# A change to a kernel

A Trainium2 kernel in raw Bass for eight cores. Each change is traced through the code before it is run; then its result is given, and at the end why.

## The inputs

From the reference program:

~~~python
D_MODEL = 2048
BATCH = 4
SEQ = 2048
DEPTH = 1
DEC_BATCH = 128
DEC_SEQ = 1
PAST_LEN = 16384
MIX_WIDTH = D_MODEL
RET_HEADS = 4
RET_HEAD_DIM = (MIX_WIDTH // 2) // RET_HEADS
RET_WIDTH = RET_HEADS * RET_HEAD_DIM
MLSTM_HEADS = 4
MLSTM_HEAD_DIM = (MIX_WIDTH // 2) // MLSTM_HEADS
MLSTM_WIDTH = MLSTM_HEADS * MLSTM_HEAD_DIM
D_FF = 4 * D_MODEL
PLE_DIM = 256
CHUNK = 128
ROPE_BASE = 10000.0
LN_EPS = 1e-5
GN_EPS = 1e-6
DEEPNORM_ALPHA = (2 * DEPTH) ** 0.25
DEEPNORM_BETA = (8 * DEPTH) ** -0.25
IN_COLS = 4 * RET_WIDTH + 4 * MLSTM_WIDTH + 2 * MLSTM_HEADS
SPLITS = tuple(int(s) for s in np.cumsum([RET_WIDTH] * 4 + [MLSTM_WIDTH] * 4 + [MLSTM_HEADS]))
F32 = jnp.float32
def setup_inputs(seed: int = 0) -> dict:
    key = jax.random.key(seed)
    ks = jax.random.split(key, 24)
    nrm = jax.random.normal
    H, Dh = MLSTM_HEADS, MLSTM_HEAD_DIM
    f_bias = jnp.broadcast_to(jnp.linspace(3.0, 6.0, H, dtype=F32), (DEPTH, H)) + 0.1 * nrm(ks[20], (DEPTH, H))
    i_bias = 0.1 * nrm(ks[21], (DEPTH, H))
    return {
        'x_prompt': nrm(ks[0], (BATCH, SEQ, D_MODEL), F32),
        'x_sample': nrm(ks[1], (DEC_BATCH, DEC_SEQ, D_MODEL), F32),
        'state_ret': 0.5 * nrm(ks[2], (DEPTH, DEC_BATCH, RET_HEADS, RET_HEAD_DIM, RET_HEAD_DIM), F32),
        'state_mlstm_C': 0.5 * nrm(ks[3], (DEPTH, DEC_BATCH, H, Dh, Dh), F32),
        'state_mlstm_n': 0.5 * nrm(ks[4], (DEPTH, DEC_BATCH, H, Dh), F32),
        'state_mlstm_m': jax.random.uniform(ks[5], (DEPTH, DEC_BATCH, H), F32, 0.0, 3.0),
        'p_prompt': nrm(ks[6], (DEPTH, BATCH, SEQ, PLE_DIM), F32),
        'p_sample': nrm(ks[7], (DEPTH, DEC_BATCH, DEC_SEQ, PLE_DIM), F32),
        'w_in': nrm(ks[8], (DEPTH, D_MODEL, IN_COLS), F32) * D_MODEL ** -0.5,
        'b_gate': jnp.concatenate([i_bias, f_bias], axis=-1),
        'ret_gn_w': 1.0 + 0.02 * nrm(ks[9], (DEPTH, RET_WIDTH), F32),
        'mlstm_gn_w': 1.0 + 0.02 * nrm(ks[10], (DEPTH, MLSTM_WIDTH), F32),
        'w_out': nrm(ks[11], (DEPTH, MIX_WIDTH, D_MODEL), F32) * MIX_WIDTH ** -0.5 * DEEPNORM_BETA,
        'ln1_g': 1.0 + 0.02 * nrm(ks[12], (DEPTH, D_MODEL), F32),
        'ln1_b': 0.02 * nrm(ks[13], (DEPTH, D_MODEL), F32),
        'w_ff1': nrm(ks[14], (DEPTH, D_MODEL, D_FF), F32) * D_MODEL ** -0.5,
        'w_ff2': nrm(ks[15], (DEPTH, D_FF, D_MODEL), F32) * D_FF ** -0.5 * DEEPNORM_BETA,
        'w_pe': nrm(ks[16], (DEPTH, PLE_DIM, D_MODEL), F32) * PLE_DIM ** -0.5 * DEEPNORM_BETA,
        'w_pe_gate': nrm(ks[17], (DEPTH, D_MODEL, D_MODEL), F32) * D_MODEL ** -0.5,
        'ln2_g': 1.0 + 0.02 * nrm(ks[18], (DEPTH, D_MODEL), F32),
        'ln2_b': 0.02 * nrm(ks[19], (DEPTH, D_MODEL), F32),
    }
~~~

## The kernel

This version passes the check below. Parts that the changes do not touch are left out, as marked.

~~~python
import numpy as np
import concourse.bass as bass
import concourse.mybir as mybir
from concourse.bass_utils import run_bass_kernel_spmd
F32 = mybir.dt.float32
BF16 = mybir.dt.bfloat16
AF = mybir.ActivationFunctionType
ALU = mybir.AluOpType
AX = mybir.AxisListType
NCORES = 8
D = 2048
TOK = 1040
ALPHA = 2.0 ** 0.25
GN_EPS = 1e-6
LN_EPS = 1e-5
G = [1.0 - 2.0 ** (-5.0 - h) for h in range(4)]
class Lane:
    def __init__(self, e, sem):
        self.e, self.sem, self.n, self.seen = e, sem, 0, {}
    def wait_ge(self, sem, v):
        if v > self.seen.get(sem.name, 0):
            self.seen[sem.name] = v
            self.e.wait_ge(sem, v)
    def step(self, ins):
        self.n += 1
        ins.then_inc(self.sem, 1)
    def settle(self):
        self.wait_ge(self.sem, self.n)
class Room:
# ... lines 30 to 32 left out
    def at(self, o, shape, dtype):
        n = 1
        for s in shape[1:]:
            n *= s
        esz = 4 if dtype == F32 else 2
        assert o % 4 == 0 and o + n * esz <= self.cap, (o, n * esz, self.cap)
        v = self.t[0:shape[0], o // 2:o // 2 + n * esz // 2]
        if dtype == F32:
            v = v.bitcast(F32)
        if len(shape) == 3:
            v = v.rearrange("p (a b) -> p a b", a=shape[1])
        elif len(shape) == 4:
            v = v.rearrange("p (a b c) -> p a b c", a=shape[1], b=shape[2])
        self.off = o + (n * esz + 31) // 32 * 32
        return v
    def new(self, shape, dtype):
        return self.at(self.off, shape, dtype)
# ... lines 50 to 53 left out
PRE_G, OWN_G, LATE_G, PG_G, FF1_G, FF2_G = {}, {}, {}, {}, {}, {}
# ... lines 55 to 67 left out
            yield a, j
# ... lines 69 to 78 stand in the diff
        for tt in range(8):
            PRE_G[hh, tt] = g; g += 1
    for hh in range(8):
# ... lines 82 to 88 left out
    for step in LATE:
# ... lines 90 to 94 left out
    for cb in range(1, 8):
        for tt in range(9):
            PG_G[cb, tt] = g; g += 1
    for fs in range(8):
# ... lines 99 to 105 stand in the diff
        for k in range(11 + st):
            M_USE["gate", st, k] = u; u += 1
# ... lines 108 to 128 left out
def build_program():
    nc = bass.Bass("TRN2", target_bir_lowering=False)
    def din(name, shape):
        return nc.dram_tensor(name, list(shape), F32, kind="ExternalInput").ap()
    def dout(name, shape):
        return nc.dram_tensor(name, list(shape), F32, kind="ExternalOutput").ap()
    xT_pre = din("xT_pre", [4, 128, 16, 256]); xT_own = din("xT_own", [4, 128, 16, 256]); xT_smp = din("xT_smp", [128, 16, 16])
    x_own = din("x_own", [1024, D]); x_smp = din("x_smp", [16, D]); pT = din("pT", [128, 2, TOK])
# ... lines 137 to 141 left out
    ln_d = din("ln_all", [4, D]); lncol_d = din("ln1_col", [128, 32])
# ... lines 143 to 146 left out
    y_own = dout("y_own", [1024, D]); y_smp = dout("y_smp", [16, D])
# ... lines 148 to 151 left out
    DB = [nc.alloc_psum_tensor("d%d" % i, [128, 512], F32) for i in range(3)]
# ... lines 153 to 155 left out
    SB = nc.alloc_psum_tensor("sb", [128, 512], F32)
    XB = nc.alloc_psum_tensor("xb", [128, 512], F32)
    MBb = MB[:].bitcast(BF16)
    R = Room(nc, 212736)
    SQ = R.new([128, 6, 128], F32)
    IDF, TRI, NEGM, SEL127, ONES, NEGMT = (SQ[:, i, :] for i in range(6))
# ... lines 162 to 170 left out
    LNC = R.new([128, 32], F32)
    MS0 = R.new([16, 4], F32)
# ... lines 173 to 178 stand in the diff
    XTP = R.at(mix0, [128, 16, 1024], BF16)
    R.off = mix0 + 33280
    xt0 = R.off
    XT = R.new([128, 16, TOK], BF16)
    wr0 = R.off
    WR = R.new([128, 4, 16, 256], BF16)
    rot0 = R.off
    ROT = [R.new([128, 512], F32) for _ in range(4)]
    R.off = rot0 + 16384
    qk0 = R.off
    QT, KT = [None, None], [None, None]
# ... lines 190 to 192 left out
    si0 = R.off
    SINIT = [R.at(si0 + 2080 * z, [128, 2, 260], F32) for z in (0, 1, 2, 3, 5, 6, 7, 4)]
    TMPA = R.at(si0 + 8 * 2080, [128, 4, 128], F32)
    sbf0 = R.off
    SBF = [R.new([128, 2, 260], BF16) for _ in range(2)]
    SNB = [R.new([128, 2, 256], BF16) for _ in range(2)]
    cs0 = R.off
# ... lines 200 to 203 left out
    R.off = cs0 + 12288
    ve0 = R.off
    VEXT = R.new([128, 8, 260], BF16)
    VX8 = [R.new([16, 260], BF16) for _ in range(2)]
    GATE = R.new([128, 8, 256], BF16)
    GT8 = [R.new([16, 256], BF16) for _ in range(2)]
    sst0 = R.off
# ... lines 211 to 229 left out
    SD = R.new([128, 8, 4], F32)
# ... lines 231 to 245 left out
    s_mt, s_dw, s_iw, s_emt, s_den, s_t0, s_t1, s_t2, s_d2 = (SMP[:, i * 4:(i + 1) * 4] for i in range(9))
# ... lines 247 to 253 stand in the diff
    PT = R.at(ms0 + 8192, [128, 2, TOK], BF16)
    SIG = [R.at(ms0 + 12352, [128, 512], F32), R.at(ve0 + 8192, [128, 512], F32)]
    WPEA = R.at(ms0 + 14400, [128, 2, 512], BF16)
    WPEB = R.at(xt0 + 16384, [128, 2, 1536], BF16)
    HT = R.at(xt0 + 16384, [128, 8, TOK], BF16)
    W1 = [R.at(rot0 + i * 4096, [128, 16, 128], BF16) for i in range(4)]
    W2 = [R.at(wr0 + i * 8192, [128, 8, 512], BF16) for i in range(4)]
    def sem(n):
        return nc.alloc_semaphore(n)
# ... lines 263 to 267 left out
    d_full = sem("d_full"); d_free = [sem("d_free%d" % i) for i in range(3)]
# ... lines 269 to 271 left out
    s_full = sem("s_full"); s_free = sem("s_free")
# ... lines 273 to 275 left out
    vones = sem("vones")
# ... lines 277 to 280 left out
    n_dve = sem("n_dve"); bn_dve = sem("bn_dve"); s2_pool = sem("s2_pool"); y2_pool = sem("y2_pool")
    qm_dve = sem("qm_dve"); ksd_dve = sem("ksd_dve"); kmb_pool = sem("kmb_pool"); snb_act = sem("snb_act")
    sbn_dve = sem("sbn_dve"); ss2_pool = sem("ss2_pool"); sy2_pool = sem("sy2_pool")
# ... lines 284 to 286 left out
    v_self = sem("v_self"); a_self = sem("a_self"); g_self = sem("g_self"); pe_self = sem("pe_self"); sp_self = sem("sp_self")
# ... lines 288 to 296 stand in the diff
    def free_of(g):
        return d_free[g % 3], g // 3
    def freed(g):
        return d_free[g % 3], g // 3 + 1
# ... lines 301 to 304 left out
    def tensor_program(e):
# ... lines 306 to 334 left out
        def acc(n):
# ... lines 336 to 338 left out
            pe.wait_ge(*freed(PRE_G[hh, tt]))
# ... lines 340 to 343 left out
            for j, bank in ((0, OB), (1, SB)):
# ... lines 345 to 351 stand in the diff
            g = PRE_G[hh, tt]
# ... lines 353 to 361 left out
            ins.then_inc(d_full, 1)
# ... lines 363 to 366 left out
        def dense(hh, i):
            kind, b, ct, half = own_half(i)
            if i == 0 and hh >= 4:
                for z in range(2):
# ... lines 371 to 375 left out
                    ins.then_inc(d_full, 1)
            g = OWN_G[hh, kind, b, ct]
            bank = DB[g % 3]
# ... lines 379 to 383 left out
            if kind == "v":
                pe.wait_ge(wr_in[2], 16 * (5 + hh))
# ... lines 386 to 392 stand in the diff
                if b < 2:
                    for dt in range(half * 8, half * 8 + 8):
                        ins = e.matmul(bank[:, :], WR[:, s, dt, ct * 128:(ct + 1) * 128], XT[:, dt, b * 512:(b + 1) * 512], start=(dt == 0), stop=(dt == 15))
# ... lines 396 to 399 left out
            if half == 1:
                ins.then_inc(d_full, 1)
# ... lines 402 to 432 left out
        def attend(a, i):
            p = a % 2
            ret = a < 4
# ... lines 436 to 477 left out
            else:
# ... lines 479 to 490 left out
                if not ret:
                    for j in range(2):
                        ins = e.matmul(OB[:, 300 + j:301 + j], KTOK[n % 3][:, j * 128:(j + 1) * 128], VEXT[:, c, 256:257], start=True, stop=True)
                ins.then_inc(o_full, 1)
                pe.wait_ge(s_free, 3 * n + 2)
                for j in range(2):
                    ins = e.matmul(SB[:, j * 256:(j + 1) * 256], KTOK[n % 3][:, j * 128:(j + 1) * 128], VEXT[:, c, 0:256], start=True, stop=True)
                ins.then_inc(s_full, 1)
# ... lines 499 to 532 stand in the diff
                pe.wait_ge(w2_in[s], 16 * ((cb - 1) // 4 + 1))
# ... lines 534 to 543 stand in the diff
                hh, i = divmod(t, NHALF)
# ... lines 545 to 547 left out
            else:
                for what, x, y in LATE[t - 8 * NHALF]:
# ... lines 550 to 557 left out
        for cb in range(1, 8):
            for tt in range(9):
                gated(cb, tt)
        for fs in range(8):
            for fl in range(8):
                ft = fs * 8 + fl
                pe.wait_ge(w1_in[ft % 4], 16 * (ft // 4 + 1))
                for tb, t0, n in ((2, 1024, 16), (0, 0, 512), (1, 512, 512)):
                    g = FF1_G[fs, fl, tb]
                    pe.wait_ge(*free_of(g))
# ... lines 568 to 582 stand in the diff
        v.wait_ge(const_in, 16 * 7)
        v.wait_ge(constp_in, 16 * 2)
        def gates(st, k):
            u = M_USE["gate", st, k]
            v.wait_ge(m_full, u + 1)
            if k == 0:
# ... lines 589 to 592 left out
                if st:
                    v.step(e.tensor_tensor(IG[0:16, 8, :], MB[0:16, 64:68], BG[0:16, 0:4], ALU.add))
                    e.tensor_tensor(SP[0:16, 8, :], MB[0:16, 68:72], BG[0:16, 4:8], ALU.add).then_inc(gate_sp, 1)
# ... lines 596 to 745 left out
        def sample_state(a, b):
# ... lines 747 to 753 left out
            scal = G[a] if a < 4 else IWB[:, b, a - 4:a - 3]
# ... lines 755 to 760 left out
        def attend(a, i):
            ret = a < 4
# ... lines 763 to 798 left out
            else:
                st = SINIT[a][:, :, 0:256]
                v.wait_ge(o_full, n + 1)
                v.wait_ge(s2_pool, n - 1)
# ... lines 803 to 808 stand in the diff
                v.step(e.bn_stats(BNS[n % 2][:], OB[:, 0:256]))
                v.settle()
                if not ret:
# ... lines 812 to 865 stand in the diff
                dense(hh, i)
                if hh == 0 and i in GATE_OWN:
                    gates(1, GATE_OWN.index(i))
# ... lines 869 to 875 stand in the diff
                        out(x, y)
                    elif what == "turn":
# ... lines 878 to 882 left out
        for cb in range(1, 8):
# ... lines 884 to 893 stand in the diff
                for tb, t0, n in ((2, 1024, 16), (0, 0, 512), (1, 512, 512)):
# ... lines 895 to 928 stand in the diff
        def gates(st, k):
            if k == 1:
                a_.wait_ge(m_free, M_USE["gate", st, 0] + 1)
                if st:
                    a_.step(e.activation(SP[0:16, 8, :], SP[0:16, 8, :], AF.Exp, scale=-1.0))
                a_.step(e.activation(SP[:, 0:8, :], SP[:, 0:8, :], AF.Exp, scale=-1.0))
# ... lines 935 to 938 left out
                e.activation(SP[:, 0:8, :], SP[:, 0:8, :], AF.Ln, bias=1.0).then_inc(gate_ln, 1)
# ... lines 940 to 951 left out
        for n in range(64):
# ... lines 953 to 956 left out
            if hh >= 4:
                ps = DB[g % 3]
# ... lines 959 to 962 left out
        def dense(hh, i):
            kind, b, ct, half = own_half(i)
            p = hh % 2
            if i == 0 and hh >= 4:
# ... lines 967 to 970 left out
                for z in range(2):
                    g = OWN_G[hh, "iw", z, 0]
                    a_.wait_ge(d_full, g + 1)
                    e.copy(IWROW[:, z * 512:(z + 1) * 512], DB[g % 3][:, :]).then_inc(freed(g)[0], 1)
            if half == 0:
                return
# ... lines 977 to 992 stand in the diff
                if kind == "q" and b < 2:
                    a_.wait_ge(qts_dve, 4 * (hh - 4) + 2 * b + ct + 1)
                for c2 in ((ct,) if b < 2 else (0, 1)):
                    src = ps[:, 0:512] if b < 2 else ps[:, c2 * 16:c2 * 16 + 16]
                    dst = (QT if kind == "q" else KT)[p][:, c2, b * 512:b * 512 + w]
                    ins = e.copy(dst, src) if kind == "q" else e.mul(dst, src, 0.0625)
                ins.then_inc(freed(g)[0], 1)
# ... lines 1000 to 1015 left out
        def attend(a, i):
            ret = a < 4
# ... lines 1018 to 1034 left out
            elif k == 1:
                a_.wait_ge(t_full, T_USE["tk", a, c] + 1)
                a_.wait_ge(s_full, 3 * (n - 2))
                e.mul(KTOK[n % 3][:], TB[:, 0:256], KDEC[:, a:a + 1] if ret else SWT[:, c, a - 4:a - 3]).then_inc(t_free, 1)
            elif k == 2:
                sample_bf(a, 2 * c + 1)
            else:
                if c > 0:
                    put_mix(a, c - 1)
                if c < 7:
                    a_.wait_ge(s_free, 3 * n + 3)
                    if not ret:
# ... lines 1047 to 1067 stand in the diff
            g = PG_G[cb, tt]
# ... lines 1069 to 1075 stand in the diff
                dense(hh, i)
                if hh == 0 and i in GATE_OWN:
                    gates(1, GATE_OWN.index(i))
# ... lines 1079 to 1085 stand in the diff
                        turn_x1(x, y)
                    elif what == "pg":
# ... lines 1088 to 1090 left out
        for cb in range(1, 8):
            for tt in range(9):
                gated(cb, tt)
            if cb == 3:
                a_.wait_ge(ln_in, 32)
                e.mul(LNB[:], LNB[:], ALPHA).then_inc(ln_act, 1)
        k = 0
        for fs in range(8):
            for fl in range(8):
                for tb, t0, n in ((2, 1024, 16), (0, 0, 512), (1, 512, 512)):
                    g = FF1_G[fs, fl, tb]
                    if k == 0:
                        a_.wait_ge(pg_pool, 72)
                    a_.wait_ge(ht_dve, k - 1)
# ... lines 1105 to 1116 stand in the diff
            e.dma_start(out=WR[:, s], in_=w_in[hh, q]).then_inc(wr_in[s], 16)
        def load_wo(cb, z):
            e.dma_start(out=WO[cb][:, 4 * z:4 * z + 4, :], in_=w_out[cb][:, 4 * z:4 * z + 4, :]).then_inc(wo_in[cb], 16)
# ... lines 1120 to 1127 left out
        load_w(1, 1, 2)
# ... lines 1129 to 1134 stand in the diff
                s = 2 * ((hh + 1) % 2)
                gp.wait_ge(d_full, PRE_G[hh - 1, 7] + 1)
# ... lines 1137 to 1142 left out
            if tt == 4 and 1 <= hh <= 4:
                e.dma_start(out=XT[:, :, (hh - 1) * 256:hh * 256], in_=xT_own[hh - 1]).then_inc(xo_in[hh - 1], 16)
            if tt == 4 and hh == 5:
                e.dma_start(out=XT[:, :, 1024:1040], in_=xT_smp).then_inc(xo_in[4], 16)
# ... lines 1147 to 1157 left out
        def dense(hh, i):
# ... lines 1159 to 1177 left out
            dst = (QT if kind == "q" else KT)[hh % 2]
# ... lines 1179 to 1202 left out
        def attend(a, i):
            ret = a < 4
# ... lines 1205 to 1209 left out
            if i == 36:
                S = SC1[0][0:16, :]
# ... lines 1212 to 1230 left out
            if k == 3:
                S = SC1[n % 2]
# ... lines 1233 to 1236 left out
                e.tensor_tensor(S[:, 0:1], S[:, 3:4], NHF, ALU.pow).then_inc(s2_pool, 1)
        def rstd(tt, k):
            np_ = np_of(tt)
            V = LNV[tt]
            gp.wait_ge(lbn_dve, k + 1)
            gp.step(e.tensor_tensor(V[0:np_, 0:1], LNA[tt][0:np_, 1:2], EPSL[0:np_, :], ALU.add))
# ... lines 1243 to 1255 stand in the diff
                load_wo(2 + z // 4, z % 4)
            if z == 28:
                gp.wait_ge(t_free, T_USE["turn", 7, 8] + 1)
                e.dma_start(out=WPG[0][:], in_=w_pg[0]).then_inc(wpg0_in, 16)
# ... lines 1260 to 1274 stand in the diff
                dense(*divmod(t, NHALF))
# ... lines 1276 to 1282 stand in the diff
            for a, j in slots(t):
                attend(a, j)
        for cb in range(1, 8):
            for tt in range(9):
                if tt == 2 and cb > 1:
                    s = (cb - 2) % 4
                    gp.wait_ge(d_full, PG_G[cb - 1, 8] + 1)
                    if cb < 5:
                        e.dma_start(out=WPG[1 + s][:], in_=w_pg[cb + 3]).then_inc(w2_in[s], 16)
# ... lines 1292 to 1294 left out
                    else:
                        e.dma_start(out=W2[s][:], in_=w_ff2[0, s]).then_inc(w2_in[s], 16)
                gated(cb, tt)
# ... lines 1298 to 1306 stand in the diff
                if ft + 4 < 64:
                    gp.wait_ge(d_full, FF1_G[fs, fl, 1] + 1)
# ... lines 1309 to 1331 stand in the diff
                         (BG, bass.AP(bg_d.tensor, 0, [[0, 128], [1, 8]]))):
            e.dma_start(out=out, in_=in_).then_inc(const_in, 16)
        e.dma_start(out=CSP[:], in_=cs_pre).then_inc(csp_in, 16)
        def load_state(n):
            a, b = divmod(n, 16)
            src = (st_ret if a < 4 else st_C)[b, a % 4].rearrange("(j p) w -> p j w", p=128)
            if n >= 4:
                sp.wait_ge(sst_out[n % 4], 16 * (n // 4))
                sp.wait_ge(snb_act, n - 3)
            e.dma_start(out=SST[n % 4][:], in_=src).then_inc(sst_in[n % 4], 16)
        def store_state(n):
            a, b = divmod(n, 16)
            dst = (o_retS_s if a < 4 else o_C_s)[b, a % 4].rearrange("(j p) w -> p j w", p=128)
            sp.wait_ge(s_free, 3 * (n // 2) + n % 2 + 1)
            e.dma_start(out=dst, in_=SST[n % 4][:]).then_inc(sst_out[n % 4], 16)
        def load_n(h):
# ... lines 1348 to 1357 stand in the diff
        sp.wait_ge(kpre_pool, 64)
        e.dma_start(out=CS[:], in_=cs_own).then_inc(cso_in, 16)
        sp.wait_ge(mp_dve, 1)
        e.dma_start(out=o_m_p, in_=MCH[0:1, 8, :]).then_inc(m_out, 16)
        sp.wait_ge(ms_dve, 1)
        e.dma_start(out=o_m_s, in_=s_mt).then_inc(m_out, 16)
        for n in range(128):
# ... lines 1365 to 1374 left out
            if b == 15:
                h = a % 4
                dst = (o_retS_p if a < 4 else o_C_p)[h].rearrange("(j p) w -> p j w", p=128)
# ... lines 1378 to 1396 left out
            if n == 118:
                sp.wait_ge(d_full, LAST_OWN + 1)
                load_x(3)
                load_x(4)
        sp.wait_ge(m_free, M_USE["sc", 7, 7] + 1)
        sp.wait_ge(qm_dve, 8)
        load_x(5)
        sp.wait_ge(o_full, 64)
        sp.wait_ge(x_full, 128)
        load_x(6)
        for i in range(4):
# ... lines 1408 to 1431 stand in the diff
        sp.wait_ge(m_out, 32)
# ... lines 1433 to 1524 left out
    R = res.results
# ... lines 1526 to 1540 left out
~~~

## The check

Each version is built for the chip and then run in the instruction-level simulator with its race detector on. The run must end, and the outputs must be finite and agree with the reference within bounds. A version can fail by a data race, a semaphore race, a deadlock, NaN or inf, wrong values, a read of memory that it has not written, or a refusal by the build. The simulator fills memory that was never written with NaN and refuses most reads of bytes that still belong to an earlier tile.

## Change 1, to the kernel above

~~~diff
--- before.py
+++ after.py
@@ -69,10 +69,12 @@
 LATE = [[({"o": "out", "t": "turn", "p": "pg"}[x[0]], int(x[1]), int(x[2])) for x in st.split() if x != "-"] for st in (
     "o00, o01, -, o10, o11, o02, o12, o20, o21, o03, o13, o22, o23, o30 t00, o31 t01, o32 t02, o33 t03, "
     "o40 t10, o41 t11, o42 t12, o43 t13, t20, o50 t21, o51 t22, o52 t23, o53 t30, o60 t31, o61 t32, "
-    "o62 t33, o63 t40, o70 t41, o71 t42, o72 t43, o73 t50, o80 t51, o81 t52, o82 t53, o83 t60, p00 t61, "
-    "p01 t62, p02 t63, p03 t70, p04 t71, p05 t72, p06 t73, p07 t80, t81, t82, t83, p08, ").strip(", ").split(", ")]
+    "o62 t33, o63 t40, o70 t41, o71 t42, o72 t43, o73 t50, o80 t51, p00 t52, p01 t53, p02 t60, p03 t61, "
+    "p04 t62, p05 t63, t70 t71, t72 t73, p06 t80, p07, p08, ").strip(", ").split(", ")]
 def ff2_at(fs, i):
-    return (i // 9, i % 9) if fs < 7 else (i % 4, i // 4)
+    if fs == 7:
+        return (i % 4, i // 4)
+    return (0, 8) if i == 0 else ((i - 1) // 8, (i - 1) % 8)
 def _tables():
     g = 0
     for hh in range(8):
@@ -99,7 +101,7 @@
         for fl in range(8):
             for tb in (2, 0, 1):
                 FF1_G[fs, fl, tb] = g; g += 1
-        for i in range(36):
+        for i in range(33):
             FF2_G[(fs,) + ff2_at(fs, i)] = g; g += 1
     u = 0
     for st in range(2):
@@ -173,6 +175,8 @@
     LST = [R.new([128, 4, 6], F32) for _ in range(9)]
     LNA = [R.new([128, 2], F32) for _ in range(9)]
     LNV = [R.new([128, 4], F32) for _ in range(9)]
+    LSTQ = R.new([128, 6], F32)
+    LNVQ = R.new([128, 4], F32)
     mix0 = R.off
     MIXT = R.new([128, 16, TOK], BF16)
     X1T = MIXT
@@ -247,7 +251,10 @@
     DG = R.new([16, 16, 4], F32)
     IWB = R.new([128, 16, 4], F32)
     WO = [R.at(o, [128, 16, 512], BF16) for o in (wr0, rot0, wr0 + 16384, xt0 + 16384)]
-    X1 = [R.at(o, [128, D], F32) for o in (qk0, si0, cs0 + 4096, xt0, xt0 + 8192, qk0 + 8320, sbf0, sst0, ve0)]
+    X1 = [R.at(o, [128, D], F32) for o in (qk0, si0, cs0 + 4096, xt0, xt0 + 8192, qk0 + 8320, sbf0, sst0)]
+    XSZ = R.at(ve0, [128, 1536], F32)
+    XS, LNGQ, LNBQ = (R.at(ve0 + 2048 * i, [128, 512], F32)[0:112, :] for i in range(3))
+    TMPS = R.at(ve0 + 6144, [128, 4, 4, 16], F32)
     LNG = R.at(si0 + 5 * 2080, [128, D], F32)
     WPG = [R.at(o, [128, 16, 256], BF16) for o in (ms0, wr0, wr0 + 8192, wr0 + 16384, wr0 + 24576)]
     LNB = R.at(ms0, [128, D], F32)
@@ -288,9 +295,9 @@
     wo_in = [sem("wo_in%d" % i) for i in range(4)]; x1_in = [sem("x1_in%d" % i) for i in range(9)]
     ln_in = sem("ln_in"); ln_act = sem("ln_act")
     lbn_dve = sem("lbn_dve"); lrs_pool = sem("lrs_pool"); lnm_dve = sem("lnm_dve"); lxn_act = sem("lxn_act")
-    lg_dve = sem("lg_dve"); lb_pool = sem("lb_pool"); lbl_dve = sem("lbl_dve")
+    lg_dve = sem("lg_dve"); lb_pool = sem("lb_pool"); lbl_dve = sem("lbl_dve"); xs_zero = sem("xs_zero"); lnq_in = sem("lnq_in")
     pt_in = sem("pt_in"); wpg0_in = sem("wpg0_in"); wpe_in = sem("wpe_in"); w1_in = [sem("w1_in%d" % i) for i in range(4)]; w2_in = [sem("w2_in%d" % i) for i in range(4)]
-    sig_act = sem("sig_act"); pg_pool = sem("pg_pool")
+    sig_act = sem("sig_act"); x1s_dve = sem("x1s_dve"); pg_pool = sem("pg_pool")
     ht_dve = sem("ht_dve"); y_out = [sem("y_out%d" % i) for i in range(9)]
     def np_of(tt):
         return 128 if tt < 8 else 16
@@ -345,7 +352,7 @@
                 ins = e.matmul(bank[:, 0:257], KTOK[n % 3][:, j * 128:(j + 1) * 128], VEXT[:, tt, 0:257], start=(tt == 0), stop=(tt == 7))
                 if tt == 7:
                     ins.then_inc(acc_full, 1)
-        pe.wait_ge(vones, 1)
+        pe.wait_ge(vones, 2)
         for n in range(64):
             hh, tt = divmod(n, 8)
             s = 2 * (hh % 2)
@@ -386,7 +393,12 @@
                 pe.wait_ge(wr_in[3], 16 * (5 + hh))
                 np_ = np_of(b)
                 for dt in range(half * 8, half * 8 + 8):
-                    ins = e.matmul(bank[0:np_, :], XT[:, dt, b * 128:b * 128 + np_], WR[:, 2:4, dt, :], start=(dt == 0), stop=(dt == 15))
+                    if b < 8:
+                        ins = e.matmul(DB[g % 3][:, :], XT[:, dt, b * 128:b * 128 + 128], WR[:, 2:4, dt, :], start=(dt == 0), stop=(dt == 15))
+                        continue
+                    for z in range(4):
+                        w = WR[:, 2 + z // 2, dt, z % 2 * 128:z % 2 * 128 + 128]
+                        ins = e.matmul(DB[g % 3][32 * z:32 * z + 16, 0:128], XT[:, dt, 1024:1040], w, start=(dt == 0), stop=(dt == 15))
             else:
                 s = 0 if kind == "q" else 1
                 pe.wait_ge(wr_in[s], 16 * (5 + hh))
@@ -499,34 +511,43 @@
                 if c > 0:
                     turn_out(a, c - 1)
         def out(tt, cb):
-            np_ = np_of(tt)
             g = LATE_G["out", tt, cb]
             pe.wait_ge(*free_of(g))
             pe.wait_ge(t_free, T_USE["turn", 7, tt] + 1)
-            pe.wait_ge(wo_in[cb], 16 * 4)
+            for z in (cb,) if tt < 8 else range(4):
+                pe.wait_ge(wo_in[z], 16 * 4)
             for et in range(16):
-                ins = e.matmul(DB[g % 3][0:np_, :], MIXT[:, et, tt * 128:tt * 128 + np_], WO[cb][:, et, :], start=(et == 0), stop=(et == 15))
+                if tt < 8:
+                    ins = e.matmul(DB[g % 3][:, :], MIXT[:, et, tt * 128:tt * 128 + 128], WO[cb][:, et, :], start=(et == 0), stop=(et == 15))
+                    continue
+                for z in range(4):
+                    ins = e.matmul(DB[g % 3][32 * z:32 * z + 16, :], MIXT[:, et, 1024:1040], WO[z][:, et, :], start=(et == 0), stop=(et == 15))
             ins.then_inc(d_full, 1)
         def turn_x1(tt, q4):
-            np_ = np_of(tt)
             g = LATE_G["turn", tt, q4]
             pe.wait_ge(*free_of(g))
             pe.wait_ge(lxn_act, tt + 1)
             for q in range(4):
                 dt = q4 * 4 + q
-                ins = e.transpose(DB[g % 3][:, q * 128:q * 128 + np_], X1[tt][0:np_, dt * 128:(dt + 1) * 128], IDF[0:np_, 0:np_])
+                if tt < 8:
+                    ins = e.transpose(DB[g % 3][:, q * 128:q * 128 + 128], X1[tt][:, dt * 128:(dt + 1) * 128], IDF)
+                else:
+                    ins = e.transpose(DB[g % 3][:, q * 128:q * 128 + 112], XS[:, q * 128:(q + 1) * 128], IDF[0:112, 0:112])
             ins.then_inc(d_full, 1)
         def gated(cb, tt):
             np_ = np_of(tt)
             g = PG_G[cb, tt]
-            bank = DB[g % 3]
+            p0 = 0 if tt < 8 else 32 * (cb // 2)
+            bank = DB[g % 3][p0:p0 + np_, :]
             if cb == 0:
                 pe.wait_ge(pt_in, 16)
                 pe.wait_ge(wpe_in, 16)
                 pe.wait_ge(wpg0_in, 16)
                 w = WPG[0]
-                for q4 in range(4):
+                for q4 in range(4 if tt < 8 else 1):
                     pe.wait_ge(*freed(LATE_G["turn", tt, q4]))
+                if tt == 8:
+                    pe.wait_ge(x1s_dve, 1)
             else:
                 s = (cb - 1) % 4
                 w = WPG[1 + s]
@@ -534,10 +555,10 @@
                 pe.wait_ge(wpe_in, 32 if cb > 1 else 16)
             pe.wait_ge(*free_of(g))
             for dt in range(16):
-                e.matmul(bank[0:np_, 0:256], X1T[:, dt, tt * 128:tt * 128 + np_], w[:, dt, :], start=(dt == 0), stop=(dt == 15))
+                e.matmul(bank[:, 0:256], X1T[:, dt, tt * 128:tt * 128 + np_], w[:, dt, :], start=(dt == 0), stop=(dt == 15))
             for pt in range(2):
                 wp = WPEA[:, pt, cb * 256:(cb + 1) * 256] if cb < 2 else WPEB[:, pt, (cb - 2) * 256:(cb - 1) * 256]
-                ins = e.matmul(bank[0:np_, 256:512], PT[:, pt, tt * 128:tt * 128 + np_], wp, start=(pt == 0), stop=(pt == 1))
+                ins = e.matmul(bank[:, 256:512], PT[:, pt, tt * 128:tt * 128 + np_], wp, start=(pt == 0), stop=(pt == 1))
             ins.then_inc(d_full, 1)
         for t in range(NSTEP):
             if t < 8 * NHALF:
@@ -568,15 +589,19 @@
                     for dt in range(16):
                         ins = e.matmul(DB[g % 3][:, 0:n], W1[ft % 4][:, dt, :], X1T[:, dt, t0:t0 + n], start=(dt == 0), stop=(dt == 15))
                     ins.then_inc(d_full, 1)
-            for i in range(36):
+            for i in range(33):
                 cb, tt = ff2_at(fs, i)
-                np_ = np_of(tt)
                 g = FF2_G[fs, cb, tt]
                 pe.wait_ge(*free_of(g))
-                pe.wait_ge(w2_in[cb], 16 * (1 + (cb < 3) + fs + 1))
+                for z in (cb,) if tt < 8 else range(4):
+                    pe.wait_ge(w2_in[z], 16 * (1 + (z < 3) + fs + 1))
                 for fl in range(8):
                     pe.wait_ge(ht_dve, 24 * fs + 3 * (fl + 1))
-                    ins = e.matmul(DB[g % 3][0:np_, :], HT[:, fl, tt * 128:tt * 128 + np_], W2[cb][:, fl, :], start=(fl == 0), stop=(fl == 7))
+                    if tt < 8:
+                        ins = e.matmul(DB[g % 3][:, :], HT[:, fl, tt * 128:tt * 128 + 128], W2[cb][:, fl, :], start=(fl == 0), stop=(fl == 7))
+                        continue
+                    for z in range(4):
+                        ins = e.matmul(DB[g % 3][32 * z:32 * z + 16, :], HT[:, fl, 1024:1040], W2[z][:, fl, :], start=(fl == 0), stop=(fl == 7))
                 ins.then_inc(d_full, 1)
     def vector_program(e):
         v = Lane(e, v_self)
@@ -803,6 +828,9 @@
                 v.wait_ge(sbf_act, n + 1)
                 if not ret:
                     e.scalar_tensor_tensor(SINIT[a][:, :, 256], SINIT[a][:, :, 256], SD[:, c, a - 4:a - 3], OB[:, 300:302], ALU.mult, ALU.add).then_inc(n_dve, 1)
+                v.wait_ge(s_full, 3 * n + 3)
+                scal = G[a] ** 128 if ret else SD[:, c, a - 4:a - 3]
+                e.scalar_tensor_tensor(st, st, scal, SB[:].rearrange("p (j w) -> p j w", j=2), ALU.mult, ALU.add).then_inc(s_free, 1)
                 if not ret:
                     den = SC1[n % 2][:, 1:2]
                     v.step(e.tensor_scalar(den, OB[:, 256:257], OB[:, 256:257], EMT[:, c, a - 4:a - 3], ALU.mult, ALU.max))
@@ -812,54 +840,75 @@
                     v.step(e.tensor_scalar(SC1[n % 2][:, 2:3], den, GN_EPS, None, ALU.mult))
                     v.settle()
                 e.bn_aggr(BNA[n % 2][:], BNS[n % 2][:]).then_inc(bn_dve, 1)
-                v.wait_ge(s_full, 3 * n + 3)
-                scal = G[a] ** 128 if ret else SD[:, c, a - 4:a - 3]
-                e.scalar_tensor_tensor(st, st, scal, SB[:].rearrange("p (j w) -> p j w", j=2), ALU.mult, ALU.add).then_inc(s_free, 1)
-        def gather(x, L, g, tt, cb, alpha):
-            np_ = np_of(tt)
-            dst = x[0:np_, cb * 512:(cb + 1) * 512]
+        def gather(x, L, g, alpha):
+            n = x.shape[0]
             v.wait_ge(d_full, g + 1)
             if alpha:
-                ins = e.scalar_tensor_tensor(dst, dst, ALPHA, DB[g % 3][0:np_, :], ALU.mult, ALU.add)
+                ins = e.scalar_tensor_tensor(x, x, ALPHA, DB[g % 3][0:n, :], ALU.mult, ALU.add)
             else:
-                ins = e.tensor_tensor(dst, dst, DB[g % 3][0:np_, :], ALU.add)
+                ins = e.tensor_tensor(x, x, DB[g % 3][0:n, :], ALU.add)
             ins.then_inc(freed(g)[0], 1)
             v.wait_ge(*freed(g))
-            v.step(e.bn_stats(L[0:np_, cb, :], dst))
+            v.step(e.bn_stats(L, x))
         def norm_moments(tt):
             np_ = np_of(tt)
             v.settle()
+            if tt == 8:
+                for z in range(4):
+                    v.step(e.tensor_copy(LST[8][0:16, z, :], LSTQ[32 * z:32 * z + 16, :]))
+                v.settle()
             e.bn_aggr(LNA[tt][0:np_, :], LST[tt][0:np_, :, :]).then_inc(lbn_dve, 1)
         def norm_shift(tt, k):
             np_ = np_of(tt)
             v.wait_ge(lrs_pool, k + 1)
-            e.tensor_scalar(LNV[tt][0:np_, 2:3], LNA[tt][0:np_, 0:1], -1.0, LNV[tt][0:np_, 1:2], ALU.mult, ALU.mult).then_inc(lnm_dve, 1)
+            ins = e.tensor_scalar(LNV[tt][0:np_, 2:3], LNA[tt][0:np_, 0:1], -1.0, LNV[tt][0:np_, 1:2], ALU.mult, ALU.mult)
+            if tt == 8:
+                v.step(ins)
+                v.settle()
+                for z in range(4):
+                    ins = e.tensor_copy(LNVQ[32 * z:32 * z + 16, 1:3], LNV[8][0:16, 1:3])
+            ins.then_inc(lnm_dve, 1)
         def out(tt, cb):
             g = LATE_G["out", tt, cb]
-            v.wait_ge(x1_in[tt], 16)
-            gather(X1[tt], LST[tt], g, tt, cb, True)
-            if cb == 3:
+            if tt < 8:
+                v.wait_ge(x1_in[tt], 16)
+                gather(X1[tt][:, cb * 512:(cb + 1) * 512], LST[tt][:, cb, :], g, True)
+            else:
+                v.wait_ge(x1_in[8], 64)
+                gather(XS, LSTQ[0:112, :], g, True)
+            if cb == 3 or tt == 8:
                 norm_moments(tt)
         def turn_x1(tt, q4):
-            np_ = np_of(tt)
             g = LATE_G["turn", tt, q4]
+            if tt == 8:
+                def col(o):
+                    return LNC[:, o:o + 16].rearrange("p (j m) -> p m j", j=4).unsqueeze(3).to_broadcast([128, 4, 4, 16])
+                v.wait_ge(d_full, g + 1)
+                src = DB[g % 3][:].rearrange("p (m j r) -> p m j r", m=4, j=4)[:, :, :, 0:16]
+                e.tensor_tensor(TMPS[:], src, col(0), ALU.mult).then_inc(freed(g)[0], 1)
+                v.wait_ge(*freed(g))
+                e.tensor_tensor(X1T[:, :, 1024:1040].rearrange("p (j m) r -> p m j r", j=4), TMPS[:], col(16), ALU.add).then_inc(x1s_dve, 1)
+                v.wait_ge(ln_act, 2)
+                e.tensor_tensor(XS, XS, LNGQ, ALU.mult).then_inc(lg_dve, 1)
+                return
             if q4 == 0:
                 v.wait_ge(d_full, g + 1)
                 for q in range(4):
-                    ins = e.tensor_scalar(X1T[:, q, tt * 128:tt * 128 + np_], DB[g % 3][:, q * 128:q * 128 + np_], LNC[:, q:q + 1], LNC[:, 16 + q:17 + q], ALU.mult, ALU.add)
+                    ins = e.tensor_scalar(X1T[:, q, tt * 128:tt * 128 + 128], DB[g % 3][:, q * 128:q * 128 + 128], LNC[:, q:q + 1], LNC[:, 16 + q:17 + q], ALU.mult, ALU.add)
                 ins.then_inc(freed(g)[0], 1)
             if q4 == 3:
                 v.wait_ge(ln_act, 1)
                 v.wait_ge(d_full, g + 1)
-                e.tensor_tensor(X1[tt][0:np_, :], X1[tt][0:np_, :], LNG[0:np_, :], ALU.mult).then_inc(lg_dve, 1)
+                e.tensor_tensor(X1[tt][:, :], X1[tt][:, :], LNG[:, :], ALU.mult).then_inc(lg_dve, 1)
         def gated(cb, tt):
             np_ = np_of(tt)
             g = PG_G[cb, tt]
             n = 9 * cb + tt
             v.wait_ge(sig_act, n + 1)
             v.wait_ge(pg_pool, n - 1)
-            S = SIG[n % 2]
-            e.tensor_tensor(S[0:np_, 256:512], DB[g % 3][0:np_, 256:512], S[0:np_, 0:256], ALU.mult).then_inc(freed(g)[0], 1)
+            p0 = 0 if tt < 8 else 32 * (cb // 2)
+            S = SIG[n % 2][p0:p0 + np_, :]
+            e.tensor_tensor(S[:, 256:512], DB[g % 3][p0:p0 + np_, 256:512], S[:, 0:256], ALU.mult).then_inc(freed(g)[0], 1)
         for t in range(NSTEP):
             if t < 8 * NHALF:
                 hh, i = divmod(t, NHALF)
@@ -869,7 +918,7 @@
             else:
                 if t - 8 * NHALF > 0:
                     for what, x, y in LATE[t - 8 * NHALF - 1]:
-                        if what == "out" and y == 3:
+                        if what == "out" and (y == 3 or x == 8):
                             norm_shift(x, x)
                 for what, x, y in LATE[t - 8 * NHALF]:
                     if what == "out":
@@ -884,10 +933,9 @@
             for tt in range(9):
                 gated(cb, tt)
         def final_gain(tt):
-            np_ = np_of(tt)
             v.wait_ge(lxn_act, 9 + tt + 1)
             v.wait_ge(ln_in, 16 * 4)
-            e.tensor_tensor(X1[tt][0:np_, :], X1[tt][0:np_, :], LNG[0:np_, :], ALU.mult).then_inc(lg_dve, 1)
+            e.tensor_tensor(X1[tt][:, :], X1[tt][:, :], LNG[:, :], ALU.mult).then_inc(lg_dve, 1)
         k = 0
         for fs in range(8):
             for fl in range(8):
@@ -895,34 +943,43 @@
                     v.wait_ge(*freed(FF1_G[fs, fl, tb]))
                     e.tensor_tensor(HT[:, fl, t0:t0 + n], SIG[k % 2][:, 0:n], SIG[k % 2][:, 0:n], ALU.mult).then_inc(ht_dve, 1)
                     k += 1
-            for i in range(36):
+            for i in range(33):
                 cb, tt = ff2_at(fs, i)
-                np_ = np_of(tt)
                 g = FF2_G[fs, cb, tt]
                 if fs == 0:
                     v.wait_ge(lb_pool, tt + 1)
                 else:
                     v.wait_ge(*freed(FF2_G[fs - 1, cb, tt]))
+                dst = X1[tt][:, cb * 512:(cb + 1) * 512] if tt < 8 else XS
                 if fs < 7:
-                    dst = X1[tt][0:np_, cb * 512:(cb + 1) * 512]
                     v.wait_ge(d_full, g + 1)
-                    e.tensor_tensor(dst, dst, DB[g % 3][0:np_, :], ALU.add).then_inc(freed(g)[0], 1)
+                    e.tensor_tensor(dst, dst, DB[g % 3][0:dst.shape[0], :], ALU.add).then_inc(freed(g)[0], 1)
                     continue
-                gather(X1[tt], LST[tt], g, tt, cb, False)
+                gather(dst, LST[tt][:, cb, :] if tt < 8 else LSTQ[0:112, :], g, False)
+                if tt == 8:
+                    norm_moments(8)
+                    continue
                 if cb == 0 and tt > 0:
                     norm_shift(tt - 1, 9 + tt - 1)
                 if cb == 2 and tt > 0:
                     final_gain(tt - 1)
                 if cb == 3:
                     norm_moments(tt)
+                    if tt == 7:
+                        norm_shift(7, 16)
         norm_shift(8, 17)
         for q in range(4):
-            x = X1[8][0:16, q * 512:(q + 1) * 512]
-            v.wait_ge(lxn_act, 9 + 8 + q + 1)
-            e.tensor_tensor(x, x, LNG[0:16, q * 512:(q + 1) * 512], ALU.mult).then_inc(lg_dve, 1)
+            x = X1[7][:, q * 512:(q + 1) * 512]
+            v.wait_ge(lxn_act, 16 + q + 1)
+            e.tensor_tensor(x, x, LNG[:, q * 512:(q + 1) * 512], ALU.mult).then_inc(lg_dve, 1)
             if q > 1:
-                v.wait_ge(lg_dve, 9 + 8 + q + 1)
-                e.tensor_tensor(x, x, LNB[0:16, q * 512:(q + 1) * 512], ALU.add).then_inc(lbl_dve, 1)
+                v.wait_ge(lg_dve, 16 + q + 1)
+                e.tensor_tensor(x, x, LNB[:, q * 512:(q + 1) * 512], ALU.add).then_inc(lbl_dve, 1)
+        v.wait_ge(lxn_act, 21)
+        v.wait_ge(lnq_in, 16 * 16)
+        v.step(e.tensor_tensor(XS, XS, LNGQ, ALU.mult))
+        v.settle()
+        e.tensor_tensor(XS, XS, LNBQ, ALU.add).then_inc(lbl_dve, 1)
     def scalar_program(e):
         a_ = Lane(e, a_self)
         a_.wait_ge(const_in, 16 * 7)
@@ -977,16 +1034,18 @@
             g = OWN_G[hh, kind, b, ct]
             ps = DB[g % 3]
             if kind == "v":
-                np_ = np_of(b)
                 a_.wait_ge(d_full, g + 1)
                 if b < 8:
                     a_.wait_ge(y2_pool, 8 * (hh - 1) + b + 1)
-                    vx, gt = VEXT[:, b, 0:256], GATE[:, b, :]
-                else:
-                    a_.wait_ge(sy2_pool, hh - 1)
-                    vx, gt = VX8[p][:, 0:256], GT8[p][:, :]
-                e.copy(vx, ps[0:np_, 0:256])
-                e.activation(gt, ps[0:np_, 256:512], AF.Silu if hh < 4 else AF.Sigmoid).then_inc(freed(g)[0], 1)
+                    e.copy(VEXT[:, b, 0:256], ps[:, 0:256])
+                    e.activation(GATE[:, b, :], ps[:, 256:512], AF.Silu if hh < 4 else AF.Sigmoid).then_inc(freed(g)[0], 1)
+                    return
+                a_.wait_ge(sy2_pool, hh - 1)
+                for z in range(2):
+                    e.copy(VX8[p][:, z * 128:z * 128 + 128], ps[32 * z:32 * z + 16, 0:128])
+                for z in range(2):
+                    ins = e.activation(GT8[p][:, z * 128:z * 128 + 128], ps[64 + 32 * z:80 + 32 * z, 0:128], AF.Silu if hh < 4 else AF.Sigmoid)
+                ins.then_inc(freed(g)[0], 1)
             elif hh >= 4:
                 a_.wait_ge(d_full, g + 1)
                 w = 512 if b < 2 else 16
@@ -1047,21 +1106,24 @@
                         a_.wait_ge(n_dve, n - 32 + 1)
                     state_bf(a, c + 1)
         def normalised(tt, k):
-            np_ = np_of(tt)
+            x, w = (X1[tt][:, :], LNV[tt]) if tt < 8 else (XS, LNVQ[0:112, :])
             a_.wait_ge(lnm_dve, k + 1)
-            e.activation(X1[tt][0:np_, :], X1[tt][0:np_, :], AF.Identity, bias=LNV[tt][0:np_, 2:3], scale=LNV[tt][0:np_, 1:2]).then_inc(lxn_act, 1)
+            e.activation(x, x, AF.Identity, bias=w[:, 2:3], scale=w[:, 1:2]).then_inc(lxn_act, 1)
         def turn_x1(tt, q4):
-            np_ = np_of(tt)
             g = LATE_G["turn", tt, q4]
             if q4 == 0:
                 if tt == 0:
                     a_.wait_ge(ln_in, 16)
                     e.mul(LNG[:], LNG[:], ALPHA).then_inc(ln_act, 1)
+                if tt == 6:
+                    a_.wait_ge(lnq_in, 16 * 8)
+                    e.mul(LNGQ, LNGQ, ALPHA).then_inc(ln_act, 1)
+                    e.mul(LNBQ, LNBQ, ALPHA).then_inc(ln_act, 1)
                 return
             a_.wait_ge(d_full, g + 1)
             for q in range(4):
                 dt = q4 * 4 + q
-                ins = e.activation(X1T[:, dt, tt * 128:tt * 128 + np_], DB[g % 3][:, q * 128:q * 128 + np_], AF.Identity, bias=LNC[:, 16 + dt:17 + dt], scale=LNC[:, dt:dt + 1])
+                ins = e.activation(X1T[:, dt, tt * 128:tt * 128 + 128], DB[g % 3][:, q * 128:q * 128 + 128], AF.Identity, bias=LNC[:, 16 + dt:17 + dt], scale=LNC[:, dt:dt + 1])
             ins.then_inc(freed(g)[0], 1)
         def gated(cb, tt):
             np_ = np_of(tt)
@@ -1069,7 +1131,8 @@
             n = 9 * cb + tt
             a_.wait_ge(d_full, g + 1)
             a_.wait_ge(pg_pool, n - 1)
-            e.activation(SIG[n % 2][0:np_, 0:256], DB[g % 3][0:np_, 0:256], AF.Sigmoid).then_inc(sig_act, 1)
+            p0 = 0 if tt < 8 else 32 * (cb // 2)
+            e.activation(SIG[n % 2][p0:p0 + np_, 0:256], DB[g % 3][p0:p0 + np_, 0:256], AF.Sigmoid).then_inc(sig_act, 1)
         for t in range(NSTEP):
             if t < 8 * NHALF:
                 hh, i = divmod(t, NHALF)
@@ -1079,7 +1142,7 @@
             else:
                 if t - 8 * NHALF > 0:
                     for what, x, y in LATE[t - 8 * NHALF - 1]:
-                        if what == "out" and y == 3:
+                        if what == "out" and (y == 3 or x == 8):
                             normalised(x, x)
                 for what, x, y in LATE[t - 8 * NHALF]:
                     if what == "turn":
@@ -1105,12 +1168,13 @@
                     a_.wait_ge(d_full, g + 1)
                     e.activation(SIG[k % 2][:, 0:n], DB[g % 3][:, 0:n], AF.Relu).then_inc(freed(g)[0], 1)
                     k += 1
-        for tt in range(8):
+        for tt in range(7):
             normalised(tt, 9 + tt)
-        a_.wait_ge(lnm_dve, 18)
+        a_.wait_ge(lnm_dve, 17)
         for q in range(4):
-            x = X1[8][0:16, q * 512:(q + 1) * 512]
-            e.activation(x, x, AF.Identity, bias=LNV[8][0:16, 2:3], scale=LNV[8][0:16, 1:2]).then_inc(lxn_act, 1)
+            x = X1[7][:, q * 512:(q + 1) * 512]
+            e.activation(x, x, AF.Identity, bias=LNV[7][:, 2:3], scale=LNV[7][:, 1:2]).then_inc(lxn_act, 1)
+        normalised(8, 17)
     def gpsimd_program(e):
         gp = Lane(e, g_self)
         def load_w(hh, q, s):
@@ -1129,6 +1193,7 @@
         load_w(1, 2, 3)
         gp.wait_ge(const_in, 16 * 7)
         e.memset(VEXT[:, :, 256:257], 1.0).then_inc(vones, 1)
+        e.memset(LNVQ[:], 0.0).then_inc(vones, 1)
         for n in range(64):
             hh, tt = divmod(n, 8)
             if tt == 1 and hh >= 1:
@@ -1243,13 +1308,17 @@
             gp.settle()
             e.tensor_tensor(V[0:np_, 1:2], V[0:np_, 0:1], NHF[0:np_, :], ALU.pow).then_inc(lrs_pool, 1)
         def gated(cb, tt):
-            np_ = np_of(tt)
             n = 9 * cb + tt
-            dst = X1[tt][0:np_, cb * 256:(cb + 1) * 256]
+            p0 = 0 if tt < 8 else 32 * (cb // 2)
+            dst = X1[tt][:, cb * 256:(cb + 1) * 256] if tt < 8 else XS[p0:p0 + 16, cb % 2 * 256:cb % 2 * 256 + 256]
             gp.wait_ge(*freed(PG_G[cb, tt]))
             if cb == 0:
                 gp.wait_ge(lg_dve, tt + 1)
-            e.tensor_tensor(dst, dst, SIG[n % 2][0:np_, 256:512], ALU.add).then_inc(pg_pool, 1)
+            if tt == 8:
+                gp.wait_ge(pg_pool, n)
+            e.tensor_tensor(dst, dst, SIG[n % 2][p0:p0 + np_of(tt), 256:512], ALU.add).then_inc(pg_pool, 1)
+            if tt == 8:
+                gp.wait_ge(pg_pool, n + 1)
         def late_loads(z):
             if z < 8:
                 gp.wait_ge(d_full, LAST_OWN + 1)
@@ -1260,15 +1329,16 @@
             if z == 30:
                 e.dma_start(out=PT[:], in_=pT).then_inc(pt_in, 16)
                 e.dma_start(out=WPEA[:], in_=w_pe[:, :, 0:512]).then_inc(wpe_in, 16)
-            if z == 37:
+            if z == 29:
+                e.memset(XSZ[:], 0.0).then_inc(xs_zero, 1)
+            if z == 36:
                 gp.wait_ge(d_full, LATE_G["out", 8, 0] + 1)
                 e.dma_start(out=WPG[1][:], in_=w_pg[1]).then_inc(w2_in[0], 16)
                 e.dma_start(out=WPG[2][:], in_=w_pg[2]).then_inc(w2_in[1], 16)
-            if z == 39:
-                gp.wait_ge(d_full, LATE_G["out", 8, 3] + 1)
+            if z == 38:
                 e.dma_start(out=WPEB[:], in_=w_pe[:, :, 512:2048]).then_inc(wpe_in, 16)
                 e.dma_start(out=WPG[3][:], in_=w_pg[3]).then_inc(w2_in[2], 16)
-            if z == 42:
+            if z == 40:
                 e.dma_start(out=WPG[4][:], in_=w_pg[4]).then_inc(w2_in[3], 16)
         for t in range(NSTEP):
             if t < 8 * NHALF:
@@ -1276,7 +1346,7 @@
             else:
                 late_loads(t - 8 * NHALF)
                 for what, x, y in LATE[t - 8 * NHALF]:
-                    if what == "out" and y == 3:
+                    if what == "out" and (y == 3 or x == 8):
                         rstd(x, x)
                     elif what == "pg":
                         gated(x, y)
@@ -1298,9 +1368,8 @@
         gp.wait_ge(d_full, LAST_PG + 1)
         e.dma_start(out=W2[2][:], in_=w_ff2[0, 2]).then_inc(w2_in[2], 16)
         def add_bias(tt, k):
-            np_ = np_of(tt)
-            x = X1[tt][0:np_, :]
-            e.tensor_tensor(x, x, LNB[0:np_, :], ALU.add).then_inc(lb_pool, 1)
+            x, b = (X1[tt][:, :], LNB[:, :]) if tt < 8 else (XS, LNBQ)
+            e.tensor_tensor(x, x, b, ALU.add).then_inc(lb_pool, 1)
         for fs in range(8):
             for fl in range(8):
                 ft = fs * 8 + fl
@@ -1309,23 +1378,23 @@
                     e.dma_start(out=W1[ft % 4][:], in_=w_ff1[ft + 4]).then_inc(w1_in[ft % 4], 16)
                 if fs == 0:
                     gp.wait_ge(pg_pool, 72)
-                    gp.wait_ge(ln_act, 2)
+                    gp.wait_ge(ln_act, 4)
                     add_bias(fl, fl)
                     if fl == 7:
                         add_bias(8, 8)
             if fs < 7:
                 for cb in range(4):
-                    gp.wait_ge(d_full, FF2_G[fs, cb, 8] + 1)
+                    gp.wait_ge(d_full, FF2_G[fs, cb, 7] + 1)
                     e.dma_start(out=W2[cb][:], in_=w_ff2[fs + 1, cb]).then_inc(w2_in[cb], 16)
         for tt in range(9):
             rstd(tt, 9 + tt)
-            if tt > 0:
+            if 0 < tt < 8:
                 gp.wait_ge(lg_dve, 9 + tt)
                 add_bias(tt - 1, 9 + tt - 1)
         for q in range(2):
-            x = X1[8][0:16, q * 512:(q + 1) * 512]
-            gp.wait_ge(lg_dve, 18 + q)
-            e.tensor_tensor(x, x, LNB[0:16, q * 512:(q + 1) * 512], ALU.add).then_inc(lb_pool, 1)
+            x = X1[7][:, q * 512:(q + 1) * 512]
+            gp.wait_ge(lg_dve, 17 + q)
+            e.tensor_tensor(x, x, LNB[:, q * 512:(q + 1) * 512], ALU.add).then_inc(lb_pool, 1)
     def sync_program(e):
         sp = Lane(e, sp_self)
         for out, in_ in ((SQ, c_sq), (RMASK, c_rmask), (SM, c_small), (GNW, gnw_d), (LNC, lncol_d), (MS0, st_m),
@@ -1348,10 +1417,13 @@
             sp.wait_ge(nn_dve, h)
             e.dma_start(out=NSM[:], in_=st_n[:, h * 256:(h + 1) * 256]).then_inc(nsm_in, 16)
         def load_x(tt):
-            src = x_own[tt * 128:(tt + 1) * 128, :] if tt < 8 else x_smp
-            e.dma_start(out=X1[tt][0:np_of(tt), :], in_=src).then_inc(x1_in[tt], 16)
+            e.dma_start(out=X1[tt][:, :], in_=x_own[tt * 128:(tt + 1) * 128, :]).then_inc(x1_in[tt], 16)
         def load_ln(dst, row):
             e.dma_start(out=dst[:], in_=bass.AP(ln_d.tensor, row * D, [[0, 128], [1, D]])).then_inc(ln_in, 16)
+        def load_lnq(row):
+            for i, t in enumerate((LNGQ, LNBQ)):
+                for z in range(4):
+                    e.dma_start(out=t[32 * z:32 * z + 16, :], in_=bass.AP(ln_d.tensor, (row + i) * D + z * 512, [[0, 16], [1, 512]])).then_inc(lnq_in, 16)
         for n in range(3):
             load_state(n)
         load_n(0)
@@ -1408,24 +1480,27 @@
             sp.wait_ge(sst_out[i], 16 * 32)
         sp.wait_ge(snb_act, 128)
         load_x(7)
-        sp.wait_ge(s_full, 192)
-        sp.wait_ge(y2_pool, 64)
-        sp.wait_ge(sy2_pool, 8)
-        load_x(8)
+        sp.wait_ge(xs_zero, 1)
+        for z in range(4):
+            e.dma_start(out=XS[32 * z:32 * z + 16, :], in_=x_smp[:, z * 512:z * 512 + 512]).then_inc(x1_in[8], 16)
+        load_lnq(0)
         sp.wait_ge(d_full, PG_G[0, 8] + 1)
         load_ln(LNB, 1)
         sp.wait_ge(lg_dve, 9)
         sp.wait_ge(lb_pool, 9)
         load_ln(LNG, 2)
         load_ln(LNB, 3)
+        load_lnq(2)
+        for tt in range(8):
+            sp.wait_ge(lb_pool, 9 + tt + 1 if tt < 7 else 18)
+            if tt == 7:
+                sp.wait_ge(lbl_dve, 2)
+            e.dma_start(out=y_own[tt * 128:(tt + 1) * 128, :], in_=X1[tt][:, :]).then_inc(y_out[tt], 16)
+        sp.wait_ge(lbl_dve, 3)
+        for z in range(4):
+            e.dma_start(out=y_smp[:, z * 512:z * 512 + 512], in_=XS[32 * z:32 * z + 16, :]).then_inc(y_out[8], 16)
         for tt in range(9):
-            np_ = np_of(tt)
-            sp.wait_ge(lb_pool, 9 + tt + 1 if tt < 8 else 19)
-            if tt == 8:
-                sp.wait_ge(lbl_dve, 2)
-            e.dma_start(out=y_own[tt * 128:(tt + 1) * 128, :] if tt < 8 else y_smp, in_=X1[tt][0:np_, :]).then_inc(y_out[tt], 16)
-        for tt in range(9):
-            sp.wait_ge(y_out[tt], 16)
+            sp.wait_ge(y_out[tt], 16 if tt < 8 else 64)
         for z in range(8):
             sp.wait_ge(sp_out[z], 16 if z < 4 else 48)
         sp.wait_ge(nn_out, 64)
~~~

### Trace

1. Hunks, in order.
 - LATE: o81..o83 and t81..t83 go; 46 steps remain (0..45). `ff2_at` and FF2_G: 33 groups instead of 36, (0,8) first for fs<7 and last for fs=7.
 - LSTQ and LNVQ are new (32 bytes each). X1[8] becomes XS/LNGQ/LNBQ of 112 rows inside XSZ at ve0, and TMPS lies at ve0+6144.
 - Semaphores xs_zero, lnq_in, x1s_dve are new; vones is waited at 2.
 - PE: the sample v/gate, out and FF2 groups go to four 32-partition quadrants of one DB bank. t80 becomes a 112-row transpose, and the gated sample rows sit at p0.
 - DVE: the attend state update moves earlier; gather, norm_*, turn_x1, gated and the tail change.
 - ACT: VX8/GT8 evacuation, normalised, the LNGQ/LNBQ scaling and the tail change.
 - Pool: LNVQ memset, XSZ memset at z=29, loads at 36/38/40, gated, add_bias and the tail change.
 - SP: load_lnq, XS load and store.

2. Do four interleaved start groups in one bank clear each other? `DB[g % 3][32 * z:32 * z + 16, ...]` has M=16 at partitions 0, 32, 64, 96, one quadrant each. The Trainium skill's PSUM page says a first matmul clears bits over its bank × the quadrants it writes, and that groups in different quadrants are independent. All four use the full 128 rows of K, so they differ in column tile only. No clearing crosses.

3. Sample v/gate columns: z=0,1 take `WR[:, 2]` halves and z=2,3 take `WR[:, 3]` halves. ACT reads v from rows 0 and 32, gate from `ps[64 + 32 * z:80 + 32 * z, 0:128]`, i.e. 64..79 and 96..111. These match, and the single increment is on the last activation.

4. Space at ve0: VEXT 8·260·2=4160; VX8 2·544 → 5248; GATE 4096 → 9344. XSZ covers 0..6144, TMPS 6144..7168, SIG[1] 8192..10240, so the new views do not overlap. The persistent growth is 64 bytes; the full sum cannot be formed from the printed lines.

5. The old load_x(8) waited for s_full 192, y2_pool 64 and sy2_pool 8. Those waits are gone; is the memset of XSZ ordered after the VEXT/VX8/GATE readers? It runs on Pool at z=29, after z=28's `gp.wait_ge(t_free, T_USE["turn", 7, 8] + 1)`. Turning head 7's sample rows follows the last state matmul on PE and consumes the sample output, which follows Pool's last y2 work. The attend bodies are partly left out, but the wait is on the last turn of the last head. SP then waits `xs_zero` before filling XS and LNGQ/LNBQ.

6. Gap rows 16..31, 48..63, 80..95: XS, LNGQ and LNBQ are zeroed; LNVQ is zeroed under vones. `gather(XS, ...)` adds DB[0:112], whose gap rows hold finite leftovers of earlier 128-row groups. Normalising multiplies them by LNVQ's 0 and adds 0, giving 0. FF2 adds finite leftovers again, and the final normalise zeroes them. Only the 16-row pieces are stored. No NaN source appears.

7. Statistics: bn_stats fills LSTQ; norm_moments settles, copies four [16,6] pieces into LST[8], settles and aggregates. norm_shift steps, settles, then copies columns 1:3 to four quadrants with lnm_dve on the last copy. DVE is strict FIFO, and each copy has one SBUF input, so the two-quadrant input hazard is not met. ACT reads LNVQ 1:2 and 2:3, matching.

8. t80: `(m j r)` with sizes 4,4,32 gives free index 128m+32j+r; `[:, :, :, 0:16]` stops at 496, inside the 112 columns written per m. XS column 128m+p in quadrant j is model column 512j+128m+p, so dt=4j+m. The output's `(j m)` split and `col` agree. The operands are one PSUM and one SBUF tensor, then two SBUF tensors at partition 0. TMPS is awaited through `freed(g)`. X1T columns 1024:1040 alias MIXT, last read by o80; d_full of t80 is later on PE.

9. Semaphore counts. x1_in[8]: 4·16=64. lnq_in: 8·16=128, then 256, both waited in full. ln_act: LNG 1, LNGQ 2, LNBQ 3, LNB 4; DVE waits 2 for LNGQ and Pool waits 4 for the biases. The second load_lnq follows lg_dve 9 and lb_pool 9, past all old readers.

10. Does the shortened schedule wait in a circle? o73 is step 33, o80 34, p00 35, t60 37, t73 42, "p06 t80" 43, p08 45. o80 needs XS, loaded after Pool's step 29. Pool's rstd(8) at 34 follows DVE's out(8,0); norm_shift and normalised follow at 35; t80 needs lxn_act 9. t60's ACT scaling needs lnq_in 128, sent just after the XS load. p08 waits t80's bank and `x1s_dve`. Each wait looks backwards.

11. Weight overlays: z=36 waits d_full of o80, which now reads all four WO buffers. WPG[1..4] and WPEB at 36, 38, 40 follow it on Pool. No old reader remains.

12. Gated sample: cb=7 gives p0=96 and columns 256..511 of quadrant 3, model columns 1792..2047, right. The two SBUF operands on DVE share p0. Pool waits `pg_pool` n before and n+1 after, which covers the cores' lack of mutual order.

13. FF2: for fs<7, (0,8) waits every `w2_in[z]`. Reload of W2[cb] waits FF2_G[fs,cb,7], later on PE than (0,8). At fs=0 DVE waits lb_pool 9, incremented at fl=7. fs=7 ends with i=32 → (0,8).

14. Tail: norm_shift(7,16) waits lrs_pool 17; Pool reaches rstd(7,16) after lg_dve 15, from final_gain(5), already done. ACT sends lxn 16 for tt=6, 17..20 for X1[7], 21 for XS. DVE lg reaches 20; Pool waits 17 and 18, so lb_pool ends at 18. lbl_dve reaches 2, then 3 after XS. SP's waits 18, 2 and 3 agree; y_out[8] gets 64.

15. The moved attend update waits s_full 3n+3 before the denominators. PE posts that after o_full and `s_free` 3n+2, which come from earlier sample-state work, not from this slot's denominators. The wait for sbf_act n+1 still precedes the write of SINIT. No cycle shows.

16. Weighing: the riskiest new access is the XSZ memset over VEXT/GATE bytes, closed by Pool's z=28 wait on t_free; next come the gap rows, closed by the two memsets. No fault stands on the printed lines, so the forecast is a pass, with residual risk in hidden lines and operand rules.

Verdict before the run: it passes the check (chance of passing: 80 in 100).

### Result

The version passed the check. It also gave the right result on a Trainium2 chip.

## Why change 1 passed

A near version failed with a data race:

~~~text
RaceCondition: Serialization hazard (Pool instruction with Q7 core 2 reading SBUF partitions 32-47 then Pool instruction with Q7 core 0 reading SBUF partitions 32-47): the earlier instruction is Pool instruction #592 and engine Pool is only synchronized with Pool instructions through #591 when the current instruction issues; two Q7 cores both reading, or both writing, the same 16 SBUF partitions at the same time can corrupt data and hang the Pool engine (seen on trn2 hardware). Make the Pool engine wait for the earlier instruction's completion before it issues the current one.
Earlier instruction:
[cut]
~~~

From that version to this one:

~~~diff
--- before.py
+++ after.py
@@ -1315,5 +1315,9 @@
             if cb == 0:
                 gp.wait_ge(lg_dve, tt + 1)
+            if tt == 8:
+                gp.wait_ge(pg_pool, n)
             e.tensor_tensor(dst, dst, SIG[n % 2][p0:p0 + np_of(tt), 256:512], ALU.add).then_inc(pg_pool, 1)
+            if tt == 8:
+                gp.wait_ge(pg_pool, n + 1)
         def late_loads(z):
             if z < 8:
~~~

The easiest place to break was Pool's `gated` on the sample rows. `p0 = 0 if tt < 8 else 32 * (cb // 2)` starts the 16-row operand at partition 32, 64 or 96 from cb=2 on, while the tiles around it start at 0. Cores count from the operand's start, so core 0 handles partitions 32-47 for the sample and core 2 handles them for a full tile.

At cb=2, tt=8, n is 26. Pool's `freed` wait inherits only DVE's `v.wait_ge(pg_pool, n - 1)`, i.e. 25, which leaves the tt=7 add (n=25) open. That fits the message: synchronised through #591, hazard with #592, core 2 then core 0 on partitions 32-47. The pair is likely these two adds.

`gp.wait_ge(pg_pool, n)` waits for 26 and closes it. `gp.wait_ge(pg_pool, n + 1)` waits for 27 before the next full tile, whose inherited wait would reach only 26. The Trainium skill's GPSIMD page says consecutive Pool instructions are no barrier between cores. That two reads also collide comes from the message.

The trace in hindsight. The forecast was right. Step 12 decided it: "Pool waits `pg_pool` n before and n+1 after, which covers the cores' lack of mutual order". It did not spell out core 2 against core 0, or that the inherited wait reaches only n-1, and step 16 ranked the XSZ memset as riskier. Recounted and standing: 46 LATE steps; t80's read ending at 496; lnq_in 128 and 256; lg_dve 20, lb_pool 18, lbl_dve 3. Steps 5 and 15 rest partly on left-out attend lines, and step 4 left the full SBUF sum open. The pass settles these doubts for the built program, and the chip run gave the right result.

To carry over. When a Pool operand's start partition changes between consecutive instructions, check that Pool waits for the earlier instruction's completion both on entering and on leaving the shifted one, and count which instruction an inherited wait really covers.
